# A change to a kernel

A Trainium2 kernel in raw Bass. Each change is traced through the code before it is run; then its result is given, and at the end why.

## The inputs

From the reference program:

~~~python
D_MODEL = 1024
BATCH = 1
SEQ = 1024
DEPTH = 2
CTX_LEN = 256
GRID_W = 64
F32 = jnp.float32
GLA_HEADS = 4
GLA_DK = 64
GLA_DV = 64
GLA_GATE_RANK = 16
GLA_GATE_NORM = 16.0
GLA_CHUNK = 64
DIFF_HEADS = 4
DIFF_DH = 32
DIFF_DV = 2 * DIFF_DH
SWA_HEADS = 8
SWA_KV_HEADS = 2
SWA_Q_PER_KV = SWA_HEADS // SWA_KV_HEADS
SWA_DH = 64
WINDOW = 128
BLOCK = 128
ROPE_BASE = 10000.0
GLA_QK_W = GLA_HEADS * GLA_DK
GLA_V_W = GLA_HEADS * GLA_DV
DIFF_QK_W = DIFF_HEADS * 2 * DIFF_DH
DIFF_V_W = DIFF_HEADS * DIFF_DV
SWA_Q_W = SWA_HEADS * SWA_DH
SWA_KV_W = SWA_KV_HEADS * SWA_DH
IN_SPLITS = (GLA_QK_W, GLA_QK_W, GLA_V_W, GLA_V_W, GLA_GATE_RANK, GLA_GATE_RANK,
             DIFF_QK_W, DIFF_QK_W, DIFF_V_W, SWA_Q_W, SWA_KV_W, SWA_KV_W)
IN_WIDTH = 2 * GLA_QK_W + 2 * GLA_V_W + 2 * GLA_GATE_RANK + 2 * DIFF_QK_W + DIFF_V_W + SWA_Q_W + 2 * SWA_KV_W
MIX_WIDTH = GLA_V_W + DIFF_V_W + SWA_Q_W
FFN_HIDDEN = ((8 * D_MODEL // 3 + 255) // 256) * 256
def setup_inputs(seed: int = 0) -> dict:
    key = jax.random.key(seed)
    ks = jax.random.split(key, 20)
    D = D_MODEL
    def nrm(k, shape, s):
        return jax.random.normal(k, shape, F32) * s
    return {
        'x': nrm(ks[0], (BATCH, SEQ, D), 1.0),
        'c': nrm(ks[1], (BATCH, D), 1.0),
        'ctx': nrm(ks[2], (BATCH, CTX_LEN, D), 1.0),
        'c_ctx': nrm(ks[3], (D,), 1.0),
        'w_ada': nrm(ks[4], (DEPTH, D, 6 * D), 0.5 * D ** -0.5),
        'b_ada': nrm(ks[5], (DEPTH, 6 * D), 0.02),
        'w_in': nrm(ks[6], (DEPTH, D, IN_WIDTH), D ** -0.5),
        'w_gla_gate': nrm(ks[7], (DEPTH, 2, GLA_GATE_RANK, GLA_QK_W), GLA_GATE_RANK ** -0.5),
        'b_gla_gate': nrm(ks[8], (DEPTH, 2, GLA_QK_W), 0.1),
        'gla_norm_g': 1.0 + nrm(ks[9], (DEPTH, GLA_DV), 0.02),
        'diff_lambda': nrm(ks[10], (DEPTH, 4, DIFF_DH), 0.1),
        'diff_norm_g': 1.0 + nrm(ks[11], (DEPTH, DIFF_DV), 0.02),
        'swa_sink': nrm(ks[12], (DEPTH, SWA_HEADS), 0.5),
        'w_out': nrm(ks[13], (DEPTH, MIX_WIDTH, D), MIX_WIDTH ** -0.5 * DN_BETA),
        'ln_g': 1.0 + nrm(ks[14], (DEPTH, 2, D), 0.02),
        'ln_b': nrm(ks[15], (DEPTH, 2, D), 0.02),
        'w_ffn_gate': nrm(ks[16], (DEPTH, D, FFN_HIDDEN), D ** -0.5),
        'w_ffn_up': nrm(ks[17], (DEPTH, D, FFN_HIDDEN), D ** -0.5),
        'w_ffn_down': nrm(ks[18], (DEPTH, FFN_HIDDEN, D), FFN_HIDDEN ** -0.5 * DN_BETA),
    }
def setup_inputs(seed=0):
    import zlib
    import numpy as np
    out = dict(_drawn_inputs(seed))
    spreads = {}
    factors = {'ctx': 5.035,
     'b_ada': 4.993,
     'w_gla_gate': 7.588,
     'b_gla_gate': 8.0,
     'gla_norm_g': 51.24,
     'diff_lambda': 8.0,
     'diff_norm_g': 44.266,
     'swa_sink': 200.0}
    for name, (base, spread) in spreads.items():
        noise = np.random.default_rng([zlib.crc32(name.encode()), seed]).standard_normal(out[name].shape)
        drawn = base * np.exp(spread * noise) if base else spread * noise
        out[name] = __import__('jax').numpy.asarray(drawn.astype(out[name].dtype))
    for name, factor in factors.items():
        out[name] = (out[name] * factor).astype(out[name].dtype)
    return out
~~~

## The kernel

This version passes the check below. Parts that the changes do not touch are left out, as marked.

~~~python
import math
from contextlib import ExitStack
import concourse.bass as bass
import concourse.mybir as mybir
F32 = mybir.dt.float32
F32R = mybir.dt.float32r
I32 = mybir.dt.int32
ALU = mybir.AluOpType
ACT = mybir.ActivationFunctionType
AX = mybir.AxisListType
P = 128
LAYERS = 2
D = 1024
KT = D // P
N_CTX, N_LAT = 256, 1024
T = N_CTX + N_LAT
CTX_TILES, LAT_TILES = N_CTX // P, N_LAT // P
TILES = CTX_TILES + LAT_TILES
BANK = 512
# ... lines 20 to 23 left out
FFN_GROUPS = FFN_TILES // 2
# ... lines 25 to 40 left out
DIFF_HEADS, DIFF_DH = 4, 32
SWA_HEADS, SWA_Q_PER_KV, SWA_DH = 8, 4, 64
SWA_KEYS = N_CTX + 3 * P
# ... lines 44 to 58 left out
        self.r, self.units, self.before = r, units, before
# ... lines 60 to 62 left out
def staggered(eng, first, end, units, lag, step, inline=1):
    inline = min(inline, end - first)
    for i in range(first, first + inline):
        for r in range(units):
            step(i, r, Live(r, units, (i - first) * units))
    if end > first + inline:
        with eng.Fori(first + inline, end) as i:
            for r in range(units):
                step(i, r, Live(r, units, None))
    for r in range(units, units + lag):
        step(end - 1, r, Live(r, units, (end - 1 - first) * units))
def allocators(nc, ctx, phase):
    def sb(name, shape, dt=F32):
        return ctx.enter_context(nc.sbuf_tensor(name, shape, dt))
    def ps(name, shape):
        return ctx.enter_context(nc.psum_tensor(name, shape, F32))
    def sem(name):
        return nc.alloc_semaphore(phase + name)
# ... lines 81 to 86 left out
    sb, _, sem = allocators(nc, ctx, f"in_w{layer}_")
    nm = f"in_w{layer}_"
# ... lines 89 to 98 left out
def first_norm(nc, t, res):
    with nc.cleanup_on_exit(), ExitStack() as ctx:
        sb, ps, sem = allocators(nc, ctx, "first_")
        uhi, ulo, ident, silu_c, weights = res["uhi"], res["ulo"], res["ident"], res["silu_c"], res["in_weights"]
        MOD_CHUNKS = 4
        WR = 3
        TURNS = 3
        GROUPS = [range(0, 4), range(4, 8), range(8, TILES)]
# ... lines 107 to 116 left out
        mv = sb("first_mv", [P, TILES, 2])
        sd = sb("first_sd", [P, TILES])
        rstd = sb("first_rstd", [P, TILES])
        nmu = sb("first_nmu", [P, TILES])
        eps = sb("first_eps", [P, 1])
        TR = ps("first_tr", [P, TURNS, 2, BANK])
# ... lines 123 to 128 left out
        st_done, mv_done, sd_done, rs_done, nm_done = sem("st_done"), sem("mv_done"), sem("sd_done"), sem("rs_done"), sem("nm_done")
# ... lines 130 to 250 left out
        def _(dve):
            def statistics(i):
                dve.wait_ge(h_in[i], 16)
                for half in range(2):
                    dve.bn_stats(stats[:, i, half, :], h[:, i, half * BANK:(half + 1) * BANK]).then_inc(st_done, 1)
                dve.wait_ge(st_done, 2 * i + 2)
                dve.bn_aggr(mv[:, i, :], stats[:, i, :, :]).then_inc(mv_done, 1)
# ... lines 258 to 284 left out
def norm_tiles(nc, t, res, kind, layer, tiles, last):
    with nc.cleanup_on_exit(), ExitStack() as ctx:
        sb, ps, sem = allocators(nc, ctx, f"norm_{kind}{layer}_")
        nm = f"norm_{kind}{layer}_"
        post = kind != "input"
        attn = kind == "attention"
        modulated = not last
        PROD = 1
        SUM = 2
        NEXT = 3 if post else 1
        SPLIT = NEXT + 1
        first_pair, end_pair = tiles[0] // 2, tiles[-1] // 2 + 1
        streams = [0, 1] if tiles[0] == 0 else [1]
        next_mod = {"input": (layer, 0, 1), "attention": (layer, 3, 4), "ffn": (layer + 1, 0, 1)}[kind]
        gate_at = 2 if attn else 5
# ... lines 300 to 306 stand in the diff
        lnb = sb(nm + "lnb", [P, D]) if post else None
        shift = sb(nm + "shift", [P, 2, KT])
        scale = sb(nm + "scale", [P, 2, KT])
        stats = sb(nm + "stats", [P, 2, 2, 2, 6])
        mv = sb(nm + "mv", [P, 2, 2, 2])
        sd = sb(nm + "sd", [P, 2, 2])
        rstd = sb(nm + "rstd", [P, 2, 2])
        nmu = sb(nm + "nmu", [P, 2, 2])
        eps = sb(nm + "eps", [P, 1])
        if attn:
# ... lines 317 to 321 left out
            Y = ps(nm + "y", [P, 2, D])
            staging = [h[:, 0, :], h[:, 1, :], x[:, 0, :], x[:, 1, :]]
            NS = len(staging)
        TR = ps(nm + "tr", [P, 2, KT, P])
# ... lines 326 to 338 left out
        const_in, eps_set, one_plus = sem("const_in"), sem("eps_set"), sem("one_plus")
# ... lines 340 to 344 left out
        gated, summed = sem("gated"), sem("summed")
        st_done, mv_done, sd_done, rs_done, nm_done, normed = (
            [sem(n + str(j)) for j in range(2)] for n in ("st_done", "mv_done", "sd_done", "rs_done", "nm_done", "normed"))
        centered, h_done = sem("centered"), sem("h_done")
        turned, u_done, u_hi, u_lo = sem("turned"), sem("u_done"), sem("u_hi"), sem("u_lo")
        h_out = [sem(f"h_out{s}") for s in range(2)]
        block = ctx.enter_context(nc.Block())
        const_loads = 16 * ((2 * len(streams) if modulated else 0) + (2 + len(streams) if post else 0))
        def count(i, u):
            return (i - first_pair) * 2 + u + 1
# ... lines 355 to 368 left out
        def src_rows(i, s):
            if kind == "input" or (attn and layer == 0):
                return t["ctx"][s * P:(s + 1) * P, :] if stream(i, s) == 0 else t["x"][bass.ds(i * 2 * P + (s * P - N_CTX), P), :]
            return t["h_mid" if not attn else "h_next"][bass.ds(i * 2 * P + s * P, P), :]
        def dst_rows(i, u):
            if last:
                return t["out"][bass.ds(i * 2 * P + (u * P - N_CTX), P), :]
# ... lines 376 to 382 stand in the diff
        def _(sp):
            def mixed_columns(sp, i, s):
                sp.dma_start(mix[:, 0, :, :], t["mix"].rearrange("(k p) n -> p k n", p=P)[:, :, bass.ds(i * 2 * P + s * P, P)]).then_inc(mix_in, 16)
            if attn:
                mixed_columns(sp, first_pair, 0)
# ... lines 388 to 391 left out
            def step(i, r, live):
# ... lines 393 to 398 left out
                if has_chunk(i, r - MUL, live, MUL):
                    u = r - MUL
                    l, cols = chunk(i, u)
                    bias = t["b_ada"][l:l + 1, cols].to_broadcast([2, BANK])
                    if not isinstance(i, int) or chunk_count(i, u) > 2:
                        wait_apart(sp, row_done, chunk_count(i, u) - 2, sp_passed)
                    sp.dma_start(aB[:, u % 2, :], bias).then_inc(bias_in[u % 2], 16)
                if live(0):
                    s = r % 2
                    if attn and not first_tile(i, r):
                        wait_count(sp, mix_lo, count(i, r) - 1)
                        mixed_columns(sp, i, s)
# ... lines 411 to 417 stand in the diff
                if has_chunk(i, r - BIAS, live, BIAS):
                    u = r - BIAS
                    l, cols = chunk(i, u)
                    rows = t["mod"][l, :, cols]
                    wait_apart(sp, row_done, chunk_count(i, u), sp_passed)
                    sp.dma_start(rows, aR[:, u % 2, :]).then_inc(row_out[u % 2], 16)
            stagger(sp, step)
            if chunked:
                for s in range(2):
# ... lines 427 to 433 stand in the diff
                if attn and live(PROD):
                    u, s = r - PROD, (r - PROD) % 2
                    pe.wait_ge(mix_lo, count(i, u))
                    wait_count(pe, gated, count(i, u) - 2)
                    first = first_tile(i, u)
                    order = [(k, half) for k in range(KT) for half in range(2)] if first else [(k, half) for half in range(2) for k in range(KT)]
                    for k, half in order:
                        if first:
                            pe.wait_ge(wo_lo, k + 1)
                        cols = slice(half * BANK, (half + 1) * BANK)
# ... lines 444 to 446 left out
                if has_chunk(i, r - MUL, live, MUL):
                    u = r - MUL
                    s = u % 2
                    pe.wait_ge(ada_in[s], 16 * (chunk_slot_count(i, u) + 1))
                    wait_count(pe, row_done, chunk_count(i, u) - 2)
# ... lines 452 to 458 stand in the diff
                    wait_count(pe, u_done, count(i, u) - 2)
                    for k in range(KT):
                        mm = pe.transpose(TR[:, s, k, :], x[:, s, k * P:(k + 1) * P], ident[:, :])
                    mm.then_inc(turned, 1)
            if modulated:
                stagger(pe, step)
        @block.vector
        def _(dve):
            if attn:
# ... lines 468 to 473 left out
            def statistics(i, u, j, src):
                s = u % 2
                for half in range(2):
                    dve.bn_stats(stats[:, s, j, half, :], src[:, s, half * BANK:(half + 1) * BANK]).then_inc(st_done[j], 1)
                wait_apart(dve, st_done[j], 2 * count(i, u), passed)
                dve.bn_aggr(mv[:, s, j, :], stats[:, s, j, :, :]).then_inc(mv_done[j], 1)
            def inverse(i, u, j):
                s = u % 2
                dve.wait_ge(sd_done[j], count(i, u))
                dve.reciprocal(rstd[:, s, j:j + 1], sd[:, s, j:j + 1]).then_inc(rs_done[j], 1)
                dve.wait_ge(rs_done[j], count(i, u))
            def normalizers(i, u, j):
                s = u % 2
# ... lines 487 to 493 stand in the diff
                    wait_count(dve, h_out[s], 16 * slot_count(i, u))
                    if modulated:
                        wait_count(dve, normed[1], count(i, u) - 2)
                    if attn:
                        dve.wait_ge(y_done, count(i, u))
                        y = Y[:, s, :]
                    else:
                        y = res["y"][:, bass.ds(i * 2 + u, 1), :].rearrange("p a b -> p (a b)")
                    dve.tensor_tensor(h[:, s, :], y, gate[:, stream(i, u), :], ALU.mult).then_inc(gated, 1)
# ... lines 503 to 517 stand in the diff
                    statistics(i, u, 1, h)
                if not post and live(SPLIT):
                    u, s = r - SPLIT, (r - SPLIT) % 2
                    dve.wait_ge(u_done, count(i, u))
                    dve.tensor_copy(uhi[:, :, bass.ds(i * 2 * P + u * P, P)], x[:, s, :].rearrange("p (k n) -> p k n", k=KT)).then_inc(u_hi, 1)
                if not post and live(NEXT):
                    normalizers(i, r - NEXT, 1)
# ... lines 525 to 533 left out
        def _(act):
# ... lines 535 to 542 left out
            if modulated:
                act.wait_ge(one_plus, 1)
            def deviation(i, u, j):
                s = u % 2
                act.wait_ge(mv_done[j], count(i, u))
                act.activation(sd[:, s, j:j + 1], mv[:, s, j, 1:2], ACT.Sqrt, bias=eps[:, 0:1]).then_inc(sd_done[j], 1)
            def normalize(i, u):
                s = u % 2
                act.wait_ge(nm_done[1], count(i, u))
# ... lines 552 to 578 stand in the diff
                    normalize(i, r - NEXT)
            stagger(act, step)
        @block.gpsimd
        def _(pool):
            pool.memset(eps[:, :], EPS).then_inc(eps_set, 1)
            for st in streams:
                if modulated:
                    for dst, at in ((shift, next_mod[1]), (scale, next_mod[2])):
                        pool.dma_start(dst[:, st, :], t["mod"][next_mod[0], 1 - st, at * D:(at + 1) * D].rearrange("(k p) -> p k", p=P)).then_inc(const_in, 16)
                if post:
                    pool.dma_start(gate[:, st, :], t["mod"][layer, 1 - st:2 - st, gate_at * D:(gate_at + 1) * D].to_broadcast([P, D])).then_inc(const_in, 16)
            if post:
                pool.dma_start(lng[:, :], t["ln_g"][layer, ln_at:ln_at + 1, :].to_broadcast([P, D])).then_inc(const_in, 16)
                pool.dma_start(lnb[:, :], t["ln_b"][layer, ln_at:ln_at + 1, :].to_broadcast([P, D])).then_inc(const_in, 16)
            if not post:
                pool.wait_ge(const_in, const_loads)
            def step(i, r, live):
                if attn and live(0):
# ... lines 597 to 603 stand in the diff
                    pool.tensor_tensor(ulo[:, :, at], x[:, s, :].rearrange("p (k n) -> p k n", k=KT), uhi[:, :, at].bitcast(F32), ALU.subtract).then_inc(u_lo, 1)
            stagger(pool, step)
def input_projection(nc, t, res, layer, begun):
    with nc.cleanup_on_exit(), ExitStack() as ctx:
        sb, ps, sem = allocators(nc, ctx, f"in{layer}_")
        nm = f"in{layer}_"
        uhi, ulo = res["uhi"], res["ulo"]
# ... lines 611 to 622 left out
        gate = sb(nm + "gate", [P, 2, 2, BANK])
# ... lines 624 to 854 left out
    sb, _, sem = allocators(nc, ctx, f"early{layer}_")
    nm = f"early{layer}_"
# ... lines 857 to 869 left out
def gated_linear_attention(nc, t, res, layer, tiles):
    with nc.cleanup_on_exit(), ExitStack() as ctx:
        sb, ps, sem = allocators(nc, ctx, f"gla{layer}_")
        nm = f"gla{layer}_"
        ident = res["ident"]
        H, STEPS, RING = 4, 5, 3
# ... lines 876 to 902 left out
        eps = sb(nm + "eps", [P, 1])
# ... lines 904 to 947 left out
        at = {name: n for n, name in enumerate(order)}
# ... lines 949 to 1392 left out
    sb, _, sem = allocators(nc, ctx, f"local{layer}_")
    nm = f"local{layer}_"
# ... lines 1395 to 1398 left out
        "bias": sb(nm + "bias", [P, 3, SWA_KEYS]),
# ... lines 1400 to 1411 left out
    for half in range(2):
# ... lines 1413 to 1417 left out
def sliding_window_attention(nc, t, res, layer, tiles):
    with nc.cleanup_on_exit(), ExitStack() as ctx:
        sb, ps, sem = allocators(nc, ctx, f"swa{layer}_")
        nm = f"swa{layer}_"
        ident = res["ident"]
        H, J = SWA_HEADS, SWA_Q_PER_KV
        LAG, RING, PTS = 2, 3, 9
        VT = TILES + 1
        scale = SWA_DH ** -0.5
# ... lines 1427 to 1431 left out
        khh, kll, qhl, bias, vT, sink = (local[n] for n in ("khh", "kll", "qhl", "bias", "vT", "sink"))
# ... lines 1433 to 1439 left out
        den2 = sb(nm + "den2", [P, RING, J])
        rden = sb(nm + "rden", [P, RING, J])
# ... lines 1442 to 1448 stand in the diff
        cs = sb(nm + "ada_c", [P, KT, 32])
        SC = ps(nm + "scores", [P, 2, 2 * BANK])
        TR = ps(nm + "tr", [P, 2, BANK])
# ... lines 1452 to 1534 left out
        def _(pe):
# ... lines 1536 to 1570 left out
            def weigh(b, c):
                last = c == key_tiles[2 * b] - 1
# ... lines 1573 to 1725 left out
def differential_attention(nc, t, res, layer, tiles):
    with nc.cleanup_on_exit(), ExitStack() as ctx:
        sb, ps, sem = allocators(nc, ctx, f"diff{layer}_")
        nm = f"diff{layer}_"
        ident = res["ident"]
        H = DIFF_HEADS
# ... lines 1732 to 1734 left out
        scale = DIFF_DH ** -0.5
        first_pair, end_pair = tiles[0] // 2, tiles[-1] // 2 + 1
# ... lines 1737 to 1767 left out
        TR = ps(nm + "tr", [P, 2, BANK])
        const_in, v_in = sem("const_in"), sem("v_in")
# ... lines 1770 to 1895 left out
        def _(act):
            act.dma_start(vT[:, :, :], t["proj"][T_DV * P:(T_DV + 2) * P, 0:T].rearrange("(i p) n -> p i n", p=P)).then_inc(v_in, 16)
            def step(i, r, live):
# ... lines 1899 to 1935 left out
        def _(pool):
# ... lines 1937 to 1940 left out
            def step(i, r, live):
# ... lines 1942 to 1955 left out
        def _(dve):
# ... lines 1957 to 1973 left out
            def step(i, r, live):
                if live(0):
                    maximum(i, r, 0)
                if live(1):
                    u, b = r - 1, (r - 1) % 2
                    at = (tile_of(i, u), slice(u % H, u % H + 1))
# ... lines 1980 to 1984 left out
                if live(WEIGH):
# ... lines 1986 to 1988 left out
                    at = bass.ds(i * 2 * P + u // H * P, P)
# ... lines 1990 to 2012 left out
def swiglu(nc, t, res, layer, last):
    with nc.cleanup_on_exit(), ExitStack() as ctx:
        sb, ps, sem = allocators(nc, ctx, f"ffn{layer}_")
        nm = f"ffn{layer}_"
        uhi, ulo, Y, ident = res["uhi"], res["ulo"], res["y"], res["ident"]
        G = FFN_GROUPS
# ... lines 2019 to 2028 left out
        raw = sb(nm + "raw", [P, 2, D])
        whi = sb(nm + "whi", [P, 3, D], F32R)
        wlo = sb(nm + "wlo", [P, 3, D], F32R)
        sg = sb(nm + "silu", [P, 2, BANK])
        hhi = sb(nm + "hhi", [P, HS, WIDTH], F32R)
        hlo = sb(nm + "hlo", [P, HS, WIDTH], F32R)
        hres = sb(nm + "hres", [P, D])
# ... lines 2036 to 2042 stand in the diff
        mv = sb(nm + "mv", [P, 2, 2])
        sd = sb(nm + "sd", [P, 2])
        rstd = sb(nm + "rstd", [P, 2])
        nmu = sb(nm + "nmu", [P, 1])
        eps = sb(nm + "eps", [P, 1])
        GT = ps(nm + "gate", [P, 2, BANK])
        UP = ps(nm + "up", [P, 2, BANK])
        ACC = ps(nm + "acc", [P, 2, BANK])
        TR = ps(nm + "tr", [P, KT, P])
# ... lines 2052 to 2055 left out
        const_in, gate_in, h_in, h_out = sem("const_in"), sem("gate_in"), sem("h_in"), sem("h_out")
        left_in = [sem(f"left_in{m}") for m in range(4)]
        eps_set, one_plus = sem("eps_set"), sem("one_plus")
        gated, summed, centered, h_done = sem("gated"), sem("summed"), sem("centered"), sem("h_done")
# ... lines 2060 to 2067 stand in the diff
        def stream(k):
            return 0 if all_tiles[k] < CTX_TILES else 1
        def x_of(k):
            return xs[(k - NT) % 2] if k >= NT else x
        def turned_of(k):
            return turns[(k - NT) % 2] if k >= NT else TR
        def chunks_of(q, f):
            whole = passes[q // G]
# ... lines 2076 to 2107 left out
        def _(sp):
# ... lines 2109 to 2114 left out
            def load_residual(k):
                if k:
                    sp.wait_ge(summed, k)
                tt = all_tiles[k]
                if k == 0 or stream(k) != stream(k - 1):
                    sp.dma_start(gate[:, :], t["mod"][layer, 1 - stream(k):2 - stream(k), 5 * D:6 * D].to_broadcast([P, D])).then_inc(gate_in, 16)
                sp.dma_start(hres[:, :], t["h_mid"][tt * P:(tt + 1) * P, :]).then_inc(h_in, 16)
            def store(k):
                tt = all_tiles[k]
# ... lines 2124 to 2134 stand in the diff
                if q - 1 - G in group_of:
                    store(norm_tile(q - 1))
# ... lines 2137 to 2142 left out
            load_weight(Q - 1, DOWN[1])
            sp.wait_ge(w_ready, Q * 6)
# ... lines 2145 to 2150 stand in the diff
            sp.wait_ge(h_out, 16 * (NT + NL))
        @block.scalar
        def _(act):
# ... lines 2154 to 2172 left out
            def deviation(k, j):
                act.wait_ge(mv_done[j], k + 1)
                if k:
                    act.wait_ge(rs_done[j], k)
                act.activation(sd[:, j:j + 1], mv[:, j, 1:2], ACT.Sqrt, bias=eps[:, 0:1]).then_inc(sd_done[j], 1)
            def normalize(k):
# ... lines 2179 to 2184 stand in the diff
                for i in range(KT):
# ... lines 2186 to 2192 stand in the diff
                k = norm_tile(q)
                turning = k is not None and not last
# ... lines 2195 to 2200 stand in the diff
                    deviation(k, 1)
                    normalize(k)
                split(q, GATE[1])
# ... lines 2204 to 2209 stand in the diff
                    modulate(k)
                silu(q, 1)
# ... lines 2212 to 2215 left out
            def high_part(k):
                at = slice(all_tiles[k] * P, (all_tiles[k] + 1) * P)
# ... lines 2218 to 2232 left out
        def _(pool):
            pool.memset(eps[:, :], EPS).then_inc(eps_set, 1)
            if not last:
# ... lines 2236 to 2243 stand in the diff
                pool.tensor_tensor(wlo[:, w % 3, :], raw[:, w % 2, :], whi[:, w % 3, :].bitcast(F32), ALU.subtract).then_inc(w_ready, 1)
            def hidden(q, f):
                for c, (t0, tn) in enumerate(chunks_of(q, f)):
# ... lines 2247 to 2250 left out
                    pool.tensor_tensor(hlo[:, s, columns(q, f, c)], sg[:, n % 2, 0:tn], hhi[:, s, columns(q, f, c)].bitcast(F32), ALU.subtract).then_inc(hid_ready, 1)
            def low_part(k):
                at = slice(all_tiles[k] * P, (all_tiles[k] + 1) * P)
                pool.wait_ge(u_hi, k + 1)
                pool.tensor_tensor(ulo[:, :, at], x_of(k)[:, :].rearrange("p (k n) -> p k n", k=KT), uhi[:, :, at].bitcast(F32), ALU.subtract).then_inc(u_lo, 1)
# ... lines 2256 to 2261 stand in the diff
                    split(q - 1, DOWN[1])
                split(q, GATE[1])
# ... lines 2264 to 2271 left out
            if not last:
                for m in range(NL):
                    low_part(NT + m)
        @block.tensor
# ... lines 2276 to 2281 stand in the diff
                    mm = pe.transpose(turned_of(k)[:, i, :], x_of(k)[:, i * P:(i + 1) * P], ident[:, :])
                mm.then_inc(turned, 1)
# ... lines 2284 to 2296 left out
            def down(q):
                pe.wait_ge(w_ready, weight(q, DOWN[1]) + 1)
                for n, (c, tt, at) in enumerate(tiles_of(q)):
                    pe.wait_ge(hid_ready, unit(q, 1, c) + 1)
                    for half in range(2):
                        y = y_count(q, n, half)
                        if y > 2:
                            pe.wait_ge(y_added, y - 2)
                        cols, rows = slice(half * BANK, (half + 1) * BANK), slice(at, at + P)
                        for f in range(2):
                            s, w = hidden_slot(q, f), weight(q, DOWN[f]) % 3
# ... lines 2308 to 2317 stand in the diff
            down(Q - 1)
            if not last:
# ... lines 2320 to 2323 left out
        def _(dve):
            def statistics(k, j):
                y = Y[:, all_tiles[k], :]
                for half in range(2):
                    dve.bn_stats(stats[:, j, half, :], y[:, half * BANK:(half + 1) * BANK]).then_inc(st_done[j], 1)
                dve.wait_ge(st_done[j], 2 * (k + 1))
                dve.bn_aggr(mv[:, j, :], stats[:, j, :, :]).then_inc(mv_done[j], 1)
            def inverse(k, j):
                dve.wait_ge(sd_done[j], k + 1)
                if j == 1 and k:
                    dve.wait_ge(normed, k)
                dve.reciprocal(rstd[:, j:j + 1], sd[:, j:j + 1]).then_inc(rs_done[j], 1)
                dve.wait_ge(rs_done[j], k + 1)
# ... lines 2337 to 2339 left out
            def residual(k):
# ... lines 2341 to 2343 left out
                dve.tensor_tensor(y, y, gate[:, :], ALU.mult).then_inc(gated, 1)
# ... lines 2345 to 2349 left out
                dve.scalar_tensor_tensor(y, hres[:, :] if k < NT else residuals[k - NT], ALPHA, y, ALU.mult, ALU.add).then_inc(summed, 1)
                dve.wait_ge(summed, k + 1)
                statistics(k, 0)
            def shifted(k):
                y = Y[:, all_tiles[k], :]
                dve.wait_ge(const_in, const_loads)
                dve.wait_ge(mv_done[0], k + 1)
                dve.scalar_tensor_tensor(y, y, mv[:, 0, 0:1], lng[:, :], ALU.subtract, ALU.mult).then_inc(centered, 1)
                inverse(k, 0)
                dve.wait_ge(centered, k + 1)
                dve.scalar_tensor_tensor(y, y, rstd[:, 0:1], lnb[:, :], ALU.mult, ALU.add).then_inc(h_done, 1)
                if not last:
                    dve.wait_ge(h_done, k + 1)
                    statistics(k, 1)
            def high_part(k):
                at = slice(all_tiles[k] * P, (all_tiles[k] + 1) * P)
# ... lines 2366 to 2373 left out
            def accumulate(q, n):
                tt = tiles_of(q)[n][1]
                for half in range(2):
                    cols = slice(half * BANK, (half + 1) * BANK)
                    dve.wait_ge(y_done, y_count(q, n, half))
                    if q % G == 0:
                        dve.tensor_copy(Y[:, tt, cols], ACC[:, half, :]).then_inc(y_added, 1)
                    else:
# ... lines 2382 to 2392 stand in the diff
                    residual(k)
                    shifted(k)
                    if not last:
# ... lines 2396 to 2410 left out
def build(nc, t):
    with ExitStack() as outer:
        outer.enter_context(nc.allow_non_contiguous_dma(reason="columns of modulation and gate biases: a few KB"))
        ident = outer.enter_context(nc.sbuf_tensor("ident", [P, P], F32))
        res = {"ident": ident, "silu_c": outer.enter_context(nc.sbuf_tensor("silu_c", [P, KT, 2], F32))}
# ... lines 2416 to 2422 left out
        def operand(ctx, name):
            res["uhi"] = ctx.enter_context(nc.sbuf_tensor(name + "_uhi", [P, KT, T], F32R))
            res["ulo"] = ctx.enter_context(nc.sbuf_tensor(name + "_ulo", [P, KT, T], F32R))
        everything = list(range(TILES))
        for layer in range(LAYERS):
            last = layer == LAYERS - 1
            tiles = everything[CTX_TILES:] if last else everything
# ... lines 2430 to 2436 left out
            with nc.cleanup_on_exit(), ExitStack() as early:
                res["early"] = early_buffers(nc, early, layer)
                gated_linear_attention(nc, t, res, layer, tiles)
                with nc.cleanup_on_exit(), ExitStack() as local:
                    res["local"] = local_buffers(nc, local, layer)
                    differential_attention(nc, t, res, layer, tiles)
# ... lines 2443 to 2450 stand in the diff
                    with nc.cleanup_on_exit(), ExitStack() as inner:
                        res["in_weights"] = projection_weights(nc, inner, layer + 1)
                        input_projection(nc, t, res, layer + 1, False)
def constants():
    import numpy as np
    f = np.float32
    out = {"ident": np.eye(P, dtype=f)}
# ... lines 2458 to 2465 left out
    for which, dim in enumerate((DIFF_DH, SWA_DH)):
# ... lines 2467 to 2486 left out
    bias = np.zeros((3, P, SWA_KEYS), f)
# ... lines 2488 to 2494 left out
def kernel(x, c, ctx, c_ctx, w_ada, b_ada, w_in, w_gla_gate, b_gla_gate, gla_norm_g, diff_lambda,
# ... lines 2496 to 2502 left out
    at = np.cumsum([0, 256, 256, 256, 256, 16, 16, 256, 256, 256, 512, 128, 128])
# ... lines 2504 to 2535 left out
~~~

## The check

Each version is built for the chip and then run in the instruction-level simulator with its race detector on. The run must end, and the outputs must be finite and agree with the reference within bounds. A version can fail by a data race, a semaphore race, a deadlock, NaN or inf, wrong values, a read of memory that it has not written, or a refusal by the build. The simulator fills memory that was never written with NaN and refuses most reads of bytes that still belong to an earlier tile. The race detector takes semaphore waits and drains, with what follows from them, as order. Queue order serves between TensorE's matmuls and transposes, except in the row-tile case below; on another engine it does not order a compute instruction's write after an earlier compute instruction's read, whatever the distance. It also counts as data races, when nothing orders them, two engines on one PSUM bank and 32-partition quadrant, reads included; two matmuls from different row tiles of one tiling mode into one bank and quadrant; and two Pool instructions in which different Q7 cores both read or both write the same 16 partitions, the cores being counted from each operand's start partition. A wait on an engine's compute instruction covers its earlier compute instructions. Most reads of SBUF or PSUM bytes last written under another tensor's name are refused, padding included.

## Change 1, to the kernel above

~~~diff
--- before.py
+++ after.py
@@ -300,7 +300,7 @@
         ln_at = 0 if attn else 1
         uhi, ulo, ident = res["uhi"], res["ulo"], res["ident"]
         hres = sb(nm + "hres", [P, 2, D]) if post else res["inputs"]["hres"]
-        h = sb(nm + "h", [P, 2, D]) if post else hres
+        h = res["late_h"] if attn else sb(nm + "h", [P, 2, D]) if post else hres
         x = sb(nm + "x", [P, 2, D]) if modulated else None
         gate = sb(nm + "gate", [P, 2, D]) if post else None
         lng = sb(nm + "lng", [P, D]) if post else None
@@ -376,7 +376,9 @@
             return t["h_mid" if attn else "h_next"][bass.ds(i * 2 * P + u * P, P), :]
         def stagger(eng, step):
             back = SPLIT if modulated else NEXT
-            staggered(eng, first_pair, end_pair, 2, back, step, inline=(back + 1) // 2 + (1 if len(streams) == 2 else 0))
+            staggered(eng, first_pair, end_pair, 2, back, step, inline=end_pair - first_pair)
+        def late(i, u):
+            return attn and i == end_pair - 1 and u >= 0
         def first_tile(i, u):
             return isinstance(i, int) and i == first_pair and u == 0
         @block.sync
@@ -411,7 +413,7 @@
                     if post or not isinstance(i, int) or count(i, r) > 2:
                         wait_count(sp, summed if post else normed[1], count(i, r) - 2)
                         sp.dma_start(hres[:, s, :], src_rows(i, s)).then_inc(h_in[s], 16)
-                if post and live(NEXT):
+                if post and live(NEXT) and not late(i, r - NEXT):
                     u = r - NEXT
                     sp.wait_ge(h_done, count(i, u))
                     sp.dma_start(dst_rows(i, u), h[:, u % 2, :]).then_inc(h_out[u % 2], 16)
@@ -427,7 +429,7 @@
                     sp.wait_ge(row_out[s], 16 * (end_pair - first_chunks))
             if post:
                 for s in range(2):
-                    sp.wait_ge(h_out[s], 16 * (end_pair - first_pair))
+                    sp.wait_ge(h_out[s], 16 * (end_pair - first_pair - (1 if attn else 0)))
         @block.tensor
         def _(pe):
             def step(i, r, live):
@@ -452,7 +454,7 @@
                     for k in range(KT):
                         mm = pe.matmul(acc[0:2, s, :], res["silu_c"][:, k, :], aW[:, s, k, :], start=(k == 0), stop=(k == KT - 1))
                     mm.then_inc(product_done, 1)
-                if live(NEXT):
+                if live(NEXT) and not late(i, r - NEXT):
                     u = r - NEXT
                     s = u % 2
                     pe.wait_ge(normed[1], count(i, u))
@@ -487,7 +489,7 @@
                 inverse(i, u, j)
                 dve.scalar_tensor_tensor(nmu[:, s, j:j + 1], mv[:, s, j, 0:1], -1.0, rstd[:, s, j:j + 1], ALU.mult, ALU.mult).then_inc(nm_done[j], 1)
             def step(i, r, live):
-                if post and live(NEXT):
+                if post and live(NEXT) and not late(i, r - NEXT):
                     normalizers(i, r - NEXT, 1)
                 if post and live(SUM):
                     u, s = r - SUM, (r - SUM) % 2
@@ -503,15 +505,16 @@
                     dve.wait_ge(gated, count(i, u))
                     dve.wait_ge(h_in[s], 16 * (slot_count(i, u) + 1))
                     dve.scalar_tensor_tensor(h[:, s, :], hres[:, s, :], ALPHA, h[:, s, :], ALU.mult, ALU.add).then_inc(summed, 1)
-                    dve.wait_ge(summed, count(i, u))
-                    statistics(i, u, 0, h)
-                    dve.wait_ge(mv_done[0], count(i, u))
-                    dve.scalar_tensor_tensor(h[:, s, :], h[:, s, :], mv[:, s, 0, 0:1], lng[:, :], ALU.subtract, ALU.mult).then_inc(centered, 1)
-                    inverse(i, u, 0)
-                    dve.wait_ge(centered, count(i, u))
-                    dve.scalar_tensor_tensor(h[:, s, :], h[:, s, :], rstd[:, s, 0:1], lnb[:, :], ALU.mult, ALU.add).then_inc(h_done, 1)
-                    dve.wait_ge(h_done, count(i, u))
-                    statistics(i, u, 1, h)
+                    if not late(i, u):
+                        dve.wait_ge(summed, count(i, u))
+                        statistics(i, u, 0, h)
+                        dve.wait_ge(mv_done[0], count(i, u))
+                        dve.scalar_tensor_tensor(h[:, s, :], h[:, s, :], mv[:, s, 0, 0:1], lng[:, :], ALU.subtract, ALU.mult).then_inc(centered, 1)
+                        inverse(i, u, 0)
+                        dve.wait_ge(centered, count(i, u))
+                        dve.scalar_tensor_tensor(h[:, s, :], h[:, s, :], rstd[:, s, 0:1], lnb[:, :], ALU.mult, ALU.add).then_inc(h_done, 1)
+                        dve.wait_ge(h_done, count(i, u))
+                        statistics(i, u, 1, h)
                 if not post and live(NEXT):
                     u = r - NEXT
                     dve.wait_ge(h_in[u % 2], 16 * (slot_count(i, u) + 1))
@@ -552,27 +555,27 @@
                 wait_count(act, u_lo, count(i, u) - 2)
                 act.activation(x[:, s, :], h[:, s, :], ACT.Identity, scale=rstd[:, s, 1:2], bias=nmu[:, s, 1:2]).then_inc(normed[1], 1)
             def step(i, r, live):
-                if post and live(NEXT):
+                if post and live(NEXT) and not late(i, r - NEXT):
                     normalize(i, r - NEXT)
                 if attn and live(0) and not first_tile(i, r):
                     s = r % 2
                     act.wait_ge(mix_in, 16 * count(i, r))
                     wait_count(act, y_done, count(i, r) - 2)
                     act.copy(mhi[:, s, :, :], mix[:, 0, :, :]).then_inc(mix_hi, 1)
-                if live(SPLIT):
+                if live(SPLIT) and not late(i, r - SPLIT):
                     u, s = r - SPLIT, (r - SPLIT) % 2
                     act.wait_ge(turned, count(i, u))
                     for k in range(KT):
                         m = act.activation(x[:, s, k * P:(k + 1) * P], TR[:, s, k, :], ACT.Identity,
                                            scale=scale[:, stream(i, u), k:k + 1], bias=shift[:, stream(i, u), k:k + 1])
                     m.then_inc(u_done, 1)
-                if post and live(SUM):
+                if post and live(SUM) and not late(i, r - SUM):
                     deviation(i, r - SUM, 0)
-                if post and live(SPLIT):
+                if post and live(SPLIT) and not late(i, r - SPLIT):
                     u, s = r - SPLIT, (r - SPLIT) % 2
                     act.wait_ge(u_done, count(i, u))
                     act.copy(uhi[:, :, bass.ds(i * 2 * P + u * P, P)], x[:, s, :].rearrange("p (k n) -> p k n", k=KT)).then_inc(u_hi, 1)
-                if post and live(SUM):
+                if post and live(SUM) and not late(i, r - SUM):
                     deviation(i, r - SUM, 1)
                 if not post and live(NEXT):
                     deviation(i, r - NEXT, 1)
@@ -597,7 +600,7 @@
                     s = r % 2
                     pool.wait_ge(mix_hi, count(i, r))
                     pool.tensor_tensor(mlo[:, s, :, :], mix[:, 0, :, :], mhi[:, s, :, :].bitcast(F32), ALU.subtract).then_inc(mix_lo, 1)
-                if modulated and live(SPLIT):
+                if modulated and live(SPLIT) and not late(i, r - SPLIT):
                     u, s = r - SPLIT, (r - SPLIT) % 2
                     at = bass.ds(i * 2 * P + u * P, P)
                     pool.wait_ge(u_hi, count(i, u))
@@ -1442,7 +1445,7 @@
         pr = sb(nm + "p", [P, RING, J, SWA_KEYS])
         pT = sb(nm + "pT", [P, PTS, BANK])
         oT = sb(nm + "oT", [P, 2, BANK])
-        AR = 4
+        AR = 3
         W = sb(nm + "ada_w", [P, AR, KT, BANK])
         B = sb(nm + "ada_b", [P, AR, P])
         R = sb(nm + "ada_rows", [P, AR, P])
@@ -2036,7 +2039,16 @@
         gate = sb(nm + "mod_gate", [P, D])
         lng = sb(nm + "lng", [P, D])
         lnb = sb(nm + "lnb", [P, D])
-        x = None if last else sb(nm + "x", [P, D])
+        x = sb(nm + "x", [P, D])
+        late_h, late_tiles = res["late_h"], list(range(TILES - 2, TILES))
+        late_lng, late_lnb = gate, hres
+        late_shift = sb(nm + "late_shift", [P, KT])
+        late_scale = sb(nm + "late_scale", [P, KT])
+        late_stats = sb(nm + "late_stats", [P, 2, 2, 6])
+        late_mean = sb(nm + "late_mean", [P, 2, 2])
+        late_sd = sb(nm + "late_sd", [P, 2])
+        late_rstd = sb(nm + "late_rstd", [P, 2])
+        late_nmu = sb(nm + "late_nmu", [P, 1])
         shift = sb(nm + "shift", [P, 2, KT])
         scale = sb(nm + "scale", [P, 2, KT])
         stats = sb(nm + "stats", [P, 2, 2, 6])
@@ -2060,8 +2072,14 @@
         st_done, mv_done, sd_done, rs_done = ([sem(n + str(j)) for j in range(2)] for n in ("st_done", "mv_done", "sd_done", "rs_done"))
         nm_done, normed = sem("nm_done"), sem("normed")
         turned, u_done, u_hi, u_lo = sem("turned"), sem("u_done"), sem("u_hi"), sem("u_lo")
+        late_in, late_plus, late_stats_done, late_mean_done, late_sd_done, late_rs_done = (
+            sem("late_in"), sem("late_plus"), sem("late_stats_done"), sem("late_mean_done"), sem("late_sd_done"), sem("late_rs_done"))
+        late_centered, late_done, late_nm_done, late_normed, late_turned = (
+            sem("late_centered"), sem("late_done"), sem("late_nm_done"), sem("late_normed"), sem("late_turned"))
+        late_u, late_hi, late_lo, late_out = sem("late_u"), sem("late_hi"), sem("late_lo"), sem("late_out")
         block = ctx.enter_context(nc.Block())
         const_loads = 16 * ((0 if last else 4) + 2)
+        LATE = len(late_tiles)
         xs = [x, hres]
         turns = [TR[:, :, :], GT[:, :, :].rearrange("p a (k n) -> p (a k) n", n=P)]
         residuals = [raw[:, 0, :], raw[:, 1, :], whi[:, 0, :].bitcast(F32), wlo[:, 0, :].bitcast(F32)]
@@ -2124,11 +2142,25 @@
                 sp.wait_ge(h_done, k + 1)
                 rows = t["out"][(tt - CTX_TILES) * P:(tt - CTX_TILES + 1) * P, :] if last else t["h_next"][tt * P:(tt + 1) * P, :]
                 sp.dma_start(rows, Y[:, tt, :]).then_inc(h_out, 16)
+            def load_late_constants():
+                for dst, at in ((late_shift, 3), (late_scale, 4)):
+                    sp.dma_start(dst[:, :], t["mod"][layer, 0, at * D:(at + 1) * D].rearrange("(k p) -> p k", p=P)).then_inc(late_in, 16)
+                sp.dma_start(late_lng[:, :], t["ln_g"][layer, 0:1, :].to_broadcast([P, D])).then_inc(late_in, 16)
+                sp.dma_start(late_lnb[:, :], t["ln_b"][layer, 0:1, :].to_broadcast([P, D])).then_inc(late_in, 16)
+            def store_late(k):
+                sp.wait_ge(late_done, k + 1)
+                sp.dma_start(t["h_mid"][late_tiles[k] * P:(late_tiles[k] + 1) * P, :], late_h[:, k, :]).then_inc(late_out, 16)
             for q in range(Q):
-                if q == 1:
+                if 0 < q <= LATE:
+                    store_late(q - 1)
+                if q == LATE + 1:
                     load_residual(0)
+                    sp.dma_start(lng[:, :], t["ln_g"][layer, 1:2, :].to_broadcast([P, D])).then_inc(const_in, 16)
+                    sp.dma_start(lnb[:, :], t["ln_b"][layer, 1:2, :].to_broadcast([P, D])).then_inc(const_in, 16)
                 load_weight(q, GATE[0])
                 load_weight(q, UPPER[0])
+                if q == 0:
+                    load_late_constants()
                 if q:
                     load_weight(q - 1, DOWN[0])
                     load_weight(q - 1, DOWN[1])
@@ -2145,6 +2177,8 @@
             for m in range(NL):
                 if m == 2:
                     sp.wait_ge(up_done, last_unit(Q - 1, 1) + 1)
+                if m == 0:
+                    sp.wait_ge(late_out, 16 * LATE)
                 sp.dma_start(residuals[m], t["h_mid"][left_tiles[m] * P:(left_tiles[m] + 1) * P, :]).then_inc(left_in[m], 16)
             for m in range(NL):
                 store(NT + m)
@@ -2179,6 +2213,8 @@
                 act.wait_ge(nm_done, k + 1)
                 if k:
                     act.wait_ge(u_lo, k if k <= NT else k - 1)
+                else:
+                    act.wait_ge(late_lo, LATE)
                 act.activation(x_of(k)[:, :], Y[:, all_tiles[k], :], ACT.Identity, scale=rstd[:, 1:2], bias=nmu[:, 0:1]).then_inc(normed, 1)
             def modulate(k):
                 act.wait_ge(turned, k + 1)
@@ -2186,7 +2222,27 @@
                     m = act.activation(x_of(k)[:, i * P:(i + 1) * P], turned_of(k)[:, i, :], ACT.Identity,
                                        scale=scale[:, stream(k), i:i + 1], bias=shift[:, stream(k), i:i + 1])
                 m.then_inc(u_done, 1)
+            def late_deviation(k, j):
+                act.wait_ge(late_mean_done, 2 * k + j + 1)
+                if k:
+                    act.wait_ge(late_rs_done, 2 * (k - 1) + j + 1)
+                act.activation(late_sd[:, j:j + 1], late_mean[:, j, 1:2], ACT.Sqrt, bias=eps[:, 0:1]).then_inc(late_sd_done, 1)
+            def late_normalize(k):
+                act.wait_ge(late_nm_done, k + 1)
+                if k:
+                    act.wait_ge(late_lo, k)
+                act.activation(x[:, :], late_h[:, k, :], ACT.Identity, scale=late_rstd[:, 1:2], bias=late_nmu[:, 0:1]).then_inc(late_normed, 1)
+            def late_modulate(k):
+                act.wait_ge(late_plus, 1)
+                act.wait_ge(late_turned, k + 1)
+                for i in range(KT):
+                    m = act.activation(x[:, i * P:(i + 1) * P], TR[:, i, :], ACT.Identity, scale=late_scale[:, i:i + 1], bias=late_shift[:, i:i + 1])
+                m.then_inc(late_u, 1)
+                at = slice(late_tiles[k] * P, (late_tiles[k] + 1) * P)
+                act.wait_ge(late_u, k + 1)
+                act.copy(uhi[:, :, at], x[:, :].rearrange("p (k n) -> p k n", k=KT)).then_inc(late_hi, 1)
             act.wait_ge(eps_set, 1)
+            late_deviation(0, 0)
             split(0, GATE[0])
             split(0, UPPER[0])
             for q in range(Q):
@@ -2195,6 +2251,11 @@
                 silu(q, 0)
                 if q:
                     split(q - 1, DOWN[1])
+                if q < LATE:
+                    if q:
+                        late_deviation(q, 0)
+                    late_deviation(q, 1)
+                    late_normalize(q)
                 if k is not None:
                     deviation(k, 0)
                 if turning:
@@ -2204,6 +2265,8 @@
                 split(q, UPPER[1])
                 if q + 1 < Q:
                     split(q + 1, GATE[0])
+                if q < LATE:
+                    late_modulate(q)
                 if turning:
                     if k == 0:
                         act.wait_ge(one_plus, 1)
@@ -2236,8 +2299,10 @@
                 for st in range(2):
                     for dst, at in ((shift, 0), (scale, 1)):
                         pool.dma_start(dst[:, st, :], t["mod"][layer + 1, 1 - st, at * D:(at + 1) * D].rearrange("(k p) -> p k", p=P)).then_inc(const_in, 16)
-            pool.dma_start(lng[:, :], t["ln_g"][layer, 1:2, :].to_broadcast([P, D])).then_inc(const_in, 16)
-            pool.dma_start(lnb[:, :], t["ln_b"][layer, 1:2, :].to_broadcast([P, D])).then_inc(const_in, 16)
+            def late_low_part(k):
+                at = slice(late_tiles[k] * P, (late_tiles[k] + 1) * P)
+                pool.wait_ge(late_hi, k + 1)
+                pool.tensor_tensor(ulo[:, :, at], x[:, :].rearrange("p (k n) -> p k n", k=KT), uhi[:, :, at].bitcast(F32), ALU.subtract).then_inc(late_lo, 1)
             def split(q, j):
                 w = weight(q, j)
                 pool.wait_ge(w_hi, w + 1)
@@ -2256,6 +2321,8 @@
             split(0, GATE[0])
             split(0, UPPER[0])
             for q in range(Q):
+                if 0 < q <= LATE:
+                    late_low_part(q - 1)
                 if not last and norm_tile(q - 1) is not None:
                     low_part(norm_tile(q - 1))
                 if q:
@@ -2276,6 +2343,8 @@
         def _(pe):
             def turn(k):
                 pe.wait_ge(normed, k + 1)
+                if k == 0:
+                    pe.wait_ge(late_u, LATE)
                 if k > NT:
                     pe.wait_ge(u_done, k - 1)
                 for i in range(KT):
@@ -2308,10 +2377,21 @@
                             mm = product(pe, ACC[:, half, :], hhi[:, s, rows], hlo[:, s, rows],
                                          whi[:, w, cols], wlo[:, w, cols], f == 0, f == 1)
                         mm.then_inc(y_done, 1)
+            def late_turn(k):
+                pe.wait_ge(late_normed, k + 1)
+                if k:
+                    pe.wait_ge(late_u, k)
+                for i in range(KT):
+                    mm = pe.transpose(TR[:, i, :], x[:, i * P:(i + 1) * P], ident[:, :])
+                mm.then_inc(late_turned, 1)
             for q in range(Q):
+                if q == G:
+                    pe.wait_ge(late_lo, LATE)
                 gate_and_up(q, 0)
                 if q:
                     down(q - 1)
+                if q < LATE:
+                    late_turn(q)
                 if norm_tile(q) is not None and not last:
                     turn(norm_tile(q))
                 gate_and_up(q, 1)
@@ -2382,11 +2462,38 @@
                         if n == 0 and half == 0:
                             dve.wait_ge(y_added, y_group(q - 1))
                         dve.tensor_tensor(Y[:, tt, cols], ACC[:, half, :], Y[:, tt, cols], ALU.add).then_inc(y_added, 1)
-            if not last:
-                dve.wait_ge(const_in, const_loads)
-                dve.tensor_scalar(scale[:, :, :], scale[:, :, :], 1.0, None, ALU.add).then_inc(one_plus, 1)
+            def late_statistics(k, j):
+                for half in range(2):
+                    dve.bn_stats(late_stats[:, j, half, :], late_h[:, k, half * BANK:(half + 1) * BANK]).then_inc(late_stats_done, 1)
+                dve.wait_ge(late_stats_done, 4 * k + 2 * j + 2)
+                dve.bn_aggr(late_mean[:, j, :], late_stats[:, j, :, :]).then_inc(late_mean_done, 1)
+            def late_inverse(k, j):
+                dve.wait_ge(late_sd_done, 2 * k + j + 1)
+                if k and j:
+                    dve.wait_ge(late_normed, k)
+                dve.reciprocal(late_rstd[:, j:j + 1], late_sd[:, j:j + 1]).then_inc(late_rs_done, 1)
+                dve.wait_ge(late_rs_done, 2 * k + j + 1)
+            def late_norm(k):
+                late_statistics(k, 0)
+                if k == 0:
+                    dve.wait_ge(late_in, 64)
+                    dve.tensor_scalar(late_scale[:, :], late_scale[:, :], 1.0, None, ALU.add).then_inc(late_plus, 1)
+                dve.wait_ge(late_mean_done, 2 * k + 1)
+                dve.scalar_tensor_tensor(late_h[:, k, :], late_h[:, k, :], late_mean[:, 0, 0:1], late_lng[:, :], ALU.subtract, ALU.mult).then_inc(late_centered, 1)
+                late_inverse(k, 0)
+                dve.wait_ge(late_centered, k + 1)
+                dve.scalar_tensor_tensor(late_h[:, k, :], late_h[:, k, :], late_rstd[:, 0:1], late_lnb[:, :], ALU.mult, ALU.add).then_inc(late_done, 1)
+                dve.wait_ge(late_done, k + 1)
+                late_statistics(k, 1)
+                late_inverse(k, 1)
+                dve.scalar_tensor_tensor(late_nmu[:, 0:1], late_mean[:, 1, 0:1], -1.0, late_rstd[:, 1:2], ALU.mult, ALU.mult).then_inc(late_nm_done, 1)
             for q in range(Q):
                 k = norm_tile(q)
+                if q < LATE:
+                    late_norm(q)
+                if q == LATE and not last:
+                    dve.wait_ge(const_in, const_loads - 32)
+                    dve.tensor_scalar(scale[:, :, :], scale[:, :, :], 1.0, None, ALU.add).then_inc(one_plus, 1)
                 if not last and norm_tile(q - 1) is not None:
                     high_part(norm_tile(q - 1))
                 if k is not None:
@@ -2443,8 +2550,9 @@
                     sliding_window_attention(nc, t, res, layer, tiles)
             with ExitStack() as ctx:
                 operand(ctx, f"second{layer}")
-                norm_tiles(nc, t, res, "attention", layer, tiles, False)
                 with ExitStack() as inner:
+                    res["late_h"] = inner.enter_context(nc.sbuf_tensor(f"late{layer}_h", [P, 2, D], F32))
+                    norm_tiles(nc, t, res, "attention", layer, tiles, False)
                     res["y"] = inner.enter_context(nc.sbuf_tensor(f"y{layer}", [P, TILES, D], F32))
                     swiglu(nc, t, res, layer, last)
                 if not last:
~~~

### Trace

**Step 1, inventory.**
- Attention `norm_tiles`: `h` becomes `res["late_h"]`, and `stagger` unrolls fully. `late(i, u)` removes the last pair's work after `summed`: norm, turn, modulate, split and store. The final `h_out` count drops by one per slot.
- Sliding window: `AR` goes 4 to 3, so W, B and R shrink.
- `swiglu` buffers: `x` always exists. New are `late_shift` to `late_nmu`, with `late_lng = gate` and `late_lnb = hres`, plus fifteen semaphores.
- SP: late constants, `store_late`, `load_residual(0)` moved to q = 3, and the lng/lnb loads moved here from Pool.
- ACT: `late_deviation`, `late_normalize`, `late_modulate`. Pool: `late_low_part`. PE: `late_turn` and a wait at `q == G`.
- DVE: `late_norm`. The `scale` plus one moves to q = 2, with `const_loads - 32`.
- `build`: `late_h` is allocated around both phases.

**Step 2, attention norm, layer 0.** Pairs are 0 to 4 and tiles 8 and 9 are late. Does a surviving wait need a missing increment? `h_done`, `normed[1]`, `u_done` and `mv_done` stop at count 8. SUM of count 9 waits `normed[1]` at 7 and count 10 waits at 8; both are met. `h_out[s]` for slot_count 4 is 64, and four stores per slot are issued. SP ends on 16·(5−0−1) = 64. The counts agree. `late_h` is written by `summed` under that same name, and the phase's block ends before `swiglu` starts.

**Step 3, AR = 3.** The loops over the ring are left out. The printed lines only shrink three buffers, so nothing can be said against them. The `swiglu` space total cannot be formed either, because HS, WIDTH and lines 2019 to 2028 are missing.

**Step 4, late DVE/ACT handshakes.** For k = 0, bn_stats gives `late_stats_done` 2, then mean 1. ACT's `late_deviation(0, 0)` gives sd 1. Centering waits mean 1, and the final affine waits centered 1 and, through `late_inverse`, rs 1. Statistics j = 1 gives stats 4 and mean 2. sd 2 comes from `late_deviation(0, 1)`, after `silu(0, 0)`, which needs PE but no late value. For k = 1, `late_stats_done` waits are 6 and 8, mean 3 and 4, sd 3 and 4. Does the second bn_aggr into `late_mean[:, 1]` overtake the first `late_nmu` read? DVE has waited sd 3, ACT made sd 3 after `late_normalize(0)`, and that waited `late_nm_done` 1. Ordered. `late_nmu` and `late_rstd[1]` are rewritten only after `late_normed` 1.

**Step 5, x, TR, uhi and ulo.** `late_normalize(1)` waits `late_lo` 1, which follows `late_hi` 1 and the copy's read. `late_turn(1)` waits `late_u` 1 before rewriting TR. The real `turn(0)` waits `late_u` 2, and `normalize(0)` waits `late_lo` 2. PE waits `late_lo` 2 at q == G, before second-pass operands; the pass lists are left out, but the late tiles at the end of the list fit this.

**Step 6, cycles.** DVE at q = 1 does `late_norm(1)` before accumulating, while PE's `down(0)` may stall on `y_added`. `late_deviation(1, 1)` sits after `silu(1, 0)` and `split(0, DOWN[1])`. With three weight slots that split needs only PE's use of GATE[0] of q = 1, ahead of `down(0)`. No cycle appears. SP's `store_late(0)` at q = 1 needs sd 1, issued before ACT's first split, and the late constants loaded at q = 0.

**Step 7, gate and hres reuse.** SP issues `load_residual(0)` at q = 3. `store_late(1)` at q = 2 waited `late_done` 2, which covers the last DVE reads of `late_lng` and `late_lnb`. The h_mid rows of tiles 8 and 9 are re-read among `left_in` after `late_out` 32. Both hold.

**Step 8, const_in in layer 0.** `const_loads` = 16·(4+2) = 96. Pool issues four DMAs worth 64. SP now issues two:
`sp.dma_start(lng[:, :], ...).then_inc(const_in, 16)` and the lnb one, at q = 3. DVE at q = 2 does
`dve.wait_ge(const_in, const_loads - 32)`, which is 64.
Can SP's increments arrive before that wait is passed? If so, 64 may be made of three Pool loads and one SP load, or of engine increments from all six. The Trainium skill's DMA page warns that two DMAs in flight on one semaphore let the later one fill the earlier one's count. Pool's queue does not order SP's queue.

**Step 9, is SP at q = 3 held behind DVE's q = 2 wait?** SP's direct waits on DVE are `late_done` 1 and 2, both from `late_norm`, ahead of the const wait. The remaining coupling is weight backpressure. SP's last load at q = 2 needs `raw[:, w % 2]` free, so the weight two earlier must be split. By the printed order that is about DOWN[1] of q = 1. Its whi/wlo slot needs the weight three earlier, GATE[0] of q = 2, read by PE. PE reads that in `gate_and_up(2, 0)`, before `down(1)`. This needs GT/UP slots from units of q = 1 and `y_added` from `down(0)`, which a DVE that has finished its q = 1 body supplies. Nothing in that chain needs DVE beyond `dve.wait_ge(const_in, 64)`. The exact product and accumulate positions in DVE's loop are left out, as are `load_weight`'s waits; no printed line forms the missing edge. SP's first act at q = 3, `load_residual(0)`, has no wait for k = 0.

**Step 10, effect.** Four Pool loads issued at phase start will normally have landed, so values are probably right. The order is nevertheless timing only: no wait stands between the Pool increments and SP's, and the value 64 has more than one set of increments. In layer 1 the 64 wait is skipped and only the full `const_loads` = 32 wait in `shifted` remains, which is clean. Layer 0's full 96 wait in `shifted` is clean too.

**Step 11, weighing.** New operands are legal: Pool touches SBUF only, ACT reads TR in PSUM, and the transposes write TR. The late chain, the reused buffers and the stores close. Unseen space and the AR ring remain possible faults. The one fault with visible lines is the partial count on `const_in`, shared by two queues. The forecast is a semaphore race in layer 0's `swiglu`.

Verdict before the run: it fails with a semaphore race (chance of passing: 36 in 100).

### Result

The version failed with a semaphore race.

~~~text
SemaphoreRace: SP (I-11521) increments semaphore 112:ffn0_const_in from 64 to 80 and is not ordered after DVE (I-18493)'s wait for it >= 64, which can be met by Pool (I-12618) (incremented it to 16), Pool (I-12619) (incremented it to 32), Pool (I-12620) (incremented it to 48), Pool (I-12621) (incremented it to 64) and also by Pool (I-12619) (incremented it to 32), Pool (I-12620) (incremented it to 48), Pool (I-12621) (incremented it to 64) and this update: on hardware the wait may pass after either.
~~~

## Trying a fix

Step 8 found this: in `ffn0_const_in`, SP's 64-to-80 increment is ordered neither after DVE's wait for 64 nor after the four Pool increments (16 to 64) it should count. SP must first wait for 64; that keeps the full count of 96 in `shifted` intact.

~~~diff
--- before.py
+++ after.py
@@ -2156,4 +2156,6 @@
                 if q == LATE + 1:
                     load_residual(0)
+                    if not last:
+                        sp.wait_ge(const_in, const_loads - 32)
                     sp.dma_start(lng[:, :], t["ln_g"][layer, 1:2, :].to_broadcast([P, D])).then_inc(const_in, 16)
                     sp.dma_start(lnb[:, :], t["ln_b"][layer, 1:2, :].to_broadcast([P, D])).then_inc(const_in, 16)
~~~

Before SP's pair only Pool's four loads can raise `const_in`, so SP's wait for 64 puts both its increments after all that DVE's wait counts. Pool issues those loads at the start without needing SP, so no cycle appears. Layer 1 skips the wait. No buffer grows. The risk left is a second fault in the unprinted ring of AR = 3 or in the late chain, hidden by this message. Chance of passing: 77 in 100.

The patched version stopped with an error in the simulator.

~~~text
RuntimeError: Attempt to update semaphore #112 ffn0_const_in but it's being used by a software dma
~~~

### A second try, on top of the first

The race report no longer appears, but the first patch fell short: SP still updates `ffn0_const_in` (semaphore 112), and the simulator refuses that update because a software DMA uses the semaphore. Pool's four loads of `shift` and `scale` are those software DMAs; SP's loads of `lng` and `lnb` at `q == LATE + 1` come through another kind of queue. Change 1 made the mixture by moving these two loads from Pool to SP with the old name. Ordering cannot cure it. SP's pair needs a semaphore of its own, counted to 32 and waited in `shifted`, while `const_in` keeps Pool's 64 and `const_loads` drops by 32. Returning the loads to Pool would undo the move. In the printed lines `late_in`, `gate_in` and `h_in` are raised by SP alone.

~~~diff
--- before.py
+++ after.py
@@ -2078,6 +2078,7 @@
             sem("late_centered"), sem("late_done"), sem("late_nm_done"), sem("late_normed"), sem("late_turned"))
         late_u, late_hi, late_lo, late_out = sem("late_u"), sem("late_hi"), sem("late_lo"), sem("late_out")
+        affine_in = sem("affine_in")
         block = ctx.enter_context(nc.Block())
-        const_loads = 16 * ((0 if last else 4) + 2)
+        const_loads = 16 * (0 if last else 4)
         LATE = len(late_tiles)
         xs = [x, hres]
@@ -2156,8 +2157,6 @@
                 if q == LATE + 1:
                     load_residual(0)
-                    if not last:
-                        sp.wait_ge(const_in, const_loads - 32)
-                    sp.dma_start(lng[:, :], t["ln_g"][layer, 1:2, :].to_broadcast([P, D])).then_inc(const_in, 16)
-                    sp.dma_start(lnb[:, :], t["ln_b"][layer, 1:2, :].to_broadcast([P, D])).then_inc(const_in, 16)
+                    sp.dma_start(lng[:, :], t["ln_g"][layer, 1:2, :].to_broadcast([P, D])).then_inc(affine_in, 16)
+                    sp.dma_start(lnb[:, :], t["ln_b"][layer, 1:2, :].to_broadcast([P, D])).then_inc(affine_in, 16)
                 load_weight(q, GATE[0])
                 load_weight(q, UPPER[0])
@@ -2435,5 +2434,5 @@
             def shifted(k):
                 y = Y[:, all_tiles[k], :]
-                dve.wait_ge(const_in, const_loads)
+                dve.wait_ge(affine_in, 32)
                 dve.wait_ge(mv_done[0], k + 1)
                 dve.scalar_tensor_tensor(y, y, mv[:, 0, 0:1], lng[:, :], ALU.subtract, ALU.mult).then_inc(centered, 1)
@@ -2495,5 +2494,5 @@
                     late_norm(q)
                 if q == LATE and not last:
-                    dve.wait_ge(const_in, const_loads - 32)
+                    dve.wait_ge(const_in, const_loads)
                     dve.tensor_scalar(scale[:, :, :], scale[:, :, :], 1.0, None, ALU.add).then_inc(one_plus, 1)
                 if not last and norm_tile(q - 1) is not None:
~~~

Each semaphore now has one issuing queue and its only printed wait takes the full count: 64 on `const_in` in layer 0, 32 on `affine_in` in both layers. That removes the refused update and the original race together. One more semaphore is taken. A left-out wait that expects 96 would deadlock, though none is likely. A fault in the late chain or the shortened ring could still show, since the last run stopped before its end. Chance of passing: 80 in 100.

The patched version passed the check.

The run confirms the patched version under the checker; it was not run on a chip. The patch cures both faults and keeps the late norm and SP's loads, at the cost of one semaphore. Counting SP's pair on `late_in` to 96 is another place. "The race report no longer appears" proves little: that run stopped on an error, so the first try's added order stays unproven. The doubt over a wait for 96 was a guess at left-out lines.

## Why change 1 failed

The rule for loads counted on one semaphore is that an increment outside the set a wait counts must be ordered after the wait or after the increments counted. It comes from the race message and the semantics of a wait for at least a count. Before the change Pool issued all six loads and DVE waited for their whole total.

The runs add a second rule: the simulator refuses SP's update of a semaphore that a software DMA uses, so ordering alone is not enough.

A chip is exposed to the race too: the Trainium skill's DMA page warns that loads in flight on one semaphore can fill each other's count. DVE could then add 1.0 to part of `scale` before its load landed. Such damage was not run and needs a very late Pool load.

The trace in hindsight. The forecast was right. Step 8 decided it and holds. Step 9 supported it by finding no printed edge from DVE's wait back to SP, which agrees with the message. The trace did not ask whether SP may update a semaphore used by Pool's software DMAs at all; the first try brought that out. So step 11 is wrong to call the partial count the one fault with visible lines, and step 10 to call layer 0's full wait clean: the lines by which Pool and SP both raise `const_in` are printed, and the simulator refuses SP's update. Step 3 (AR ring, space), step 5 (pass lists), steps 6 and 9 (weight order, `load_weight` waits, DVE accumulation) and step 7 (which tiles `left_in` holds) rested on left-out lines. The patched version keeps all of those parts and passes, which settles their doubts for the checker only.

To carry over. When a wait is lowered to a partial total, check that every increment it does not count is ordered after that wait or after the increments it counts; otherwise the partial count can be met by the wrong loads. When the loads are split between two queues, check also that both may update that semaphore: the simulator refused SP's update of one that Pool's software DMAs use, and a semaphore of their own for SP's loads removed the refusal.
